# A change to a kernel

A Trainium2 kernel in raw Bass. Each change is traced through the code before it is run; then its result is given, and at the end why.

## The inputs

From the reference program:

~~~python
D_MODEL = 2048
BATCH = 1
SEQ = 256
DEPTH = 1
D_MIX = D_MODEL
SSM_WIDTH = D_MIX // 2
SSM_GROUP = 16
SSM_GROUPS = SSM_WIDTH // SSM_GROUP
SSM_STATE = 64
NSA_WIDTH = D_MIX - SSM_WIDTH
HEAD_DIM = 64
NSA_HEADS = NSA_WIDTH // HEAD_DIM
KV_HEADS = 4
Q_PER_KV = NSA_HEADS // KV_HEADS
KV_WIDTH = KV_HEADS * HEAD_DIM
CMP_BLOCK = 32
CMP_STRIDE = 16
CMP_HIDDEN = 256
SLC_BLOCK = 64
SLC_TOPK = 16
WINDOW = 512
Q_BLOCK = 128
SLC_Q_BLOCK = 64
REL_BUCKETS = 32
REL_MAX_DIST = 128
D_FF = 4 * D_MODEL
EPS = 1e-6
NEG = -1e30
FORCED_SCORE = 1e4
D_IN = SSM_WIDTH + NSA_WIDTH + 6 * KV_WIDTH + 3 * NSA_HEADS
kernel_name = "hymba_s5_nsa_hybrid_block"
~~~

The reference program's inputs, by name, type and shape:

~~~text
x: float32 [1, 256, 2048]
norm1_w: float32 [1, 2048]
w_in: float32 [1, 2048, 3632]
ssm_a_re: float32 [1, 64, 64]
ssm_a_im: float32 [1, 64, 64]
ssm_log_dt: float32 [1, 64]
ssm_b_re: float32 [1, 64, 64, 16]
ssm_b_im: float32 [1, 64, 64, 16]
ssm_c_re: float32 [1, 64, 16, 64]
ssm_c_im: float32 [1, 64, 16, 64]
ssm_d: float32 [1, 64, 16]
w_glu: float32 [1, 1024, 1024]
b_glu: float32 [1, 1024]
pe_ck: float32 [1, 32, 64]
w_ck1: float32 [1, 2048, 256]
w_ck2: float32 [1, 256, 64]
pe_cv: float32 [1, 32, 64]
w_cv1: float32 [1, 2048, 256]
w_cv2: float32 [1, 256, 64]
w_out: float32 [1, 2048, 2048]
norm2_w: float32 [1, 2048]
w_up: float32 [1, 2048, 8192]
w_down: float32 [1, 8192, 2048]
rel_table: float32 [32, 16]
norm_f_w: float32 [2048]
~~~

## The kernel

This version passes the check below. Parts that the changes do not touch are left out, as marked.

~~~python
import math
from contextlib import ExitStack
import numpy as np
import concourse.bass as bass
from concourse import mybir
SEQ, D = 256, 2048
TILES = SEQ // 128
KT = D // 128
HEADS, HD, KV = 16, 64, 4
D_IN = 3632
N_CMP, CMP_PAD = 15, 16
D_FF = 4 * D
FF_HALF = D_FF // 2
PAIRS, OCTETS = 32, 8
# ... lines 15 to 32 left out
def hybrid_layer(nc, x, w_in, w_glu, w_out, w_up, w_down, w_ck1, w_cv1, nf, params, bc, buckets, out):
# ... lines 34 to 65 left out
    with ctx:
        BASE = 16512
        K = 1024
        def at(name, shape, dt, off):
            return nc.alloc_sbuf_tensor_at(name, shape, dt, offset=BASE + int(off * K))
        def sem(name):
            return ctx.enter_context(nc.semaphore(name))
        raw = [at(f"raw{i}", [128, 2048], fp32, 8 * i) for i in range(SLOTS)]
        wlo = [at(f"wlo{i}", [128, 2048], f32r, 8 * i) for i in range(SLOTS)]
        whi = [at(f"whi{i}", [128, 2048], f32r, 32 + 8 * i) for i in range(2)]
# ... lines 76 to 84 stand in the diff
        lg = [at("logits0", [128, 2, 384], fp32, 108), at("logits1", [128, 2, 384], fp32, 152)]
        BL = at("b_T", [128, OCTETS, 2, 128], fp32, 96)
        CL = at("c_blocks", [128, 2, PAIRS, 32], fp32, 104)
        CS = [at(f"cos_sin{i}", [128, 2, 2, 256], fp32, 112 + 4 * i) for i in range(2)]
# ... lines 89 to 91 left out
        uT = at("u_T", [128, OCTETS, 256], fp32, 124)
        qT = at("q_T", [128, 8, 256], fp32, 132)
        junk = [at(f"junk{i}", [128, 1024], fp32, 124 + 4 * i) for i in range(2)]
        kdup = [at(f"k_dup{a}", [128, KV, 256], fp32, 140 + 4 * a) for a in range(2)]
        vrow = [at(f"v_rows{a}", [128, TILES, 256], fp32, 148 + 2 * a) for a in range(2)]
        kcat = at("k_cat", [128, 2 * KV * 128 + 8], fp32, 152)
        hrow = at("hidden_rows", [64, 512], fp32, 152)
        diag = at("row_scales", [128, TILES, 128], fp32, 140)
# ... lines 100 to 111 left out
        kcmp = small("k_cmp_T", [128, KV, 32])
        nmax = [small(f"neg_max{i}", [128, 4]) for i in range(2)]
        esum = [small(f"exp_sum{i}", [128, 4]) for i in range(2)]
        alpha = [small(f"alpha{i}", [128, 2, 4]) for i in range(2)]
        cst = small("cmp_stats", [128, 4, TILES * HEADS])
# ... lines 117 to 121 left out
        bias = at("bias_neg", [128, HEADS, 256], fp32, 164)
        biasc = at("bias_cmp_neg", [128, TILES, HEADS, CMP_PAD], fp32, 180)
        M = at("rot_prod", [128, 2, 2, 256], fp32, 182)
        W = at("rot_in", [128, 2, 256], fp32, 186)
# ... lines 126 to 132 stand in the diff
        brow = at("bias_row", [HEADS, BIAS_W], fp32, 198)
        lcmp = biasc[:, :, :, :].rearrange("p t h n -> p (t h) n")
        coef = at("coefs", [128, 12, PAIRS], fp32, 182)
# ... lines 136 to 139 left out
        parts = at("row_parts", [128, TILES, 4], fp32, 206.625)
# ... lines 141 to 148 left out
        ident = P("ident")
        tv = P("tv")
        G = [ctx.enter_context(nc.psum_tensor(f"gemm{i}", [128, 2, 512], fp32)) for i in range(2)]
        BU = [ctx.enter_context(nc.psum_tensor(f"bu{i}", [128, 2, 256], fp32)) for i in range(2)]
        OB = ctx.enter_context(nc.psum_tensor("o_bank", [128, 512], fp32))
        YB = ctx.enter_context(nc.psum_tensor("y_bank", [128, 512], fp32))
        hid_ps = OB[0:64, :]
        TB = [BU[0][:, :, :].rearrange("p a b -> p (a b)"), BU[1][:, :, :].rearrange("p a b -> p (a b)"),
# ... lines 157 to 164 stand in the diff
        hi_ready, lo_ready, piece_used = sem("hi_ready"), sem("lo_ready"), sem("piece_used")
        bias_row_ready, bias_out, bias_in, biasc_ready = (sem(n) for n in (
            "bias_row_ready", "bias_out", "bias_in", "biasc_ready"))
        bias_mm, zeroed, coef_step, coef_act = (sem(n) for n in ("bias_mm", "zeroed", "coef_step", "coef_act"))
        b_prod, b_blocks, b_T, b_T_out, c_blocks = (sem(n) for n in (
            "b_prod_done", "b_blocks_done", "b_T_done", "b_T_out", "c_blocks_done"))
        ss_ready, std_ready, rinv_ready, diag_ready = (sem(n) for n in (
            "ss_ready", "std_ready", "rinv_ready", "diag_ready"))
        own_sums = sem("own_sums")
        sum_ready, root_loaded = sem("sum_ready"), sem("root_loaded")
        h_tr, h_hi, h_lo = sem("h_tr"), sem("h_hi"), sem("h_lo")
        u_ready, kc_ready, q_ready, gate_ready, kv_ready = (sem(n) for n in (
            "u_ready", "kc_ready", "q_ready", "gate_ready", "kv_ready"))
        tab_work, tab_frac, tab_trig = sem("tab_work"), sem("tab_frac"), sem("tab_trig")
        bu_done, ssm_prod, ssm_rot, ssm_scan, ssm_back, ssm_state, y_done, y_out = (sem(n) for n in (
            "bu_done", "ssm_prod", "ssm_rot", "ssm_scan", "ssm_back", "ssm_state", "y_done", "y_out"))
# ... lines 181 to 192 stand in the diff
        relu_ready, sq_ready, mlp_hi, mlp_lo = (sem(n) for n in ("relu_ready", "sq_ready", "mlp_hi_done", "mlp_lo_done"))
        gained = sem("gained")
        fin_step, stored = sem("fin_step"), sem("stored")
        STEPS = []
        def pair_slot(k):
            if k % 2 == 0 and k // 2 + 1 < PAIRS // 2:
                STEPS.append(("tab", k // 2 + 1))
            if k % 2 == 1 and k // 2 + 1 < PAIRS // 2:
                STEPS.append(("trig", k // 2 + 1))
            if k + 1 < PAIRS:
                STEPS.append(("bu", k + 1))
            if k < PAIRS:
                STEPS.append(("rot", k))
                STEPS.append(("back", k))
            if 1 <= k <= PAIRS:
                STEPS.append(("state", k - 1))
            if k >= 2 and k - 2 < PAIRS:
                STEPS.append(("y", k - 2))
        slots = iter(range(PAIRS + 2))
        PROD = [("in", c) for c in range(5)] + [("gate", 0), ("in", 5), ("in", 6)]
        prod_no = {p: i for i, p in enumerate(PROD)}
# ... lines 214 to 216 left out
        SLOT_END = {("in", 4, 0): [("hidden", 0), ("hid_T", 0)],
                    ("in", 4, 1): [("hid_T_out", 0), ("cmp_kv", 0)], ("in", 4, 2): [("cmp_kv_out", 0)],
                    ("gate", 0, 0): [("cmp_l", 0)], ("in", 5, 0): [("cmp_l_out", 0), ("cmp_l", 1)],
# ... lines 220 to 228 stand in the diff
                break
            STEPS.extend([("split", s), ("product", s)])
            if kind != "cmp" and pending is not None:
                STEPS.append(("evac", pending))
                if pending == 0:
                    STEPS.append(("trig", 0))
                    STEPS.append(("bu", 0))
                if pending == 2:
                    STEPS.append(("flat", 0))
                pending = None
            STEPS.extend(AFTER.get((kind, c, g), []))
# ... lines 240 to 245 left out
            STEPS.extend(SLOT_END.get((kind, c, g), []))
        STEPS.append(("evac", pending))
        for k in slots:
            pair_slot(k)
        G0, O0 = first_piece[("glu", 0)], first_piece[("out", 0)]
        def split(s):
            STEPS.append(("split", s))
        AT_HEAD = {h: G0 + h - 2 for h in range(2, 6)}
        AT_HEAD.update({12: O0, 14: O0 + 1})
# ... lines 255 to 273 stand in the diff
                STEPS.append(("glu_mix", (h - 5) // 2))
            if h == HEADS:
# ... lines 276 to 282 stand in the diff
            STEPS.append(("product", s))
            if (s - O0) % 4 == 0:
                STEPS.append(("add", (s - O0) // 4 - 1))
        STEPS.append(("add", 3))
# ... lines 287 to 299 left out
        def _(sp):
# ... lines 301 to 315 left out
            def load_piece(s):
                kind, c, g = STREAM[s]
                src = source(kind, c, g)
                if s >= SLOTS:
                    sp.wait_ge(piece_used, s - SLOTS + 1)
                n = src.shape[1] * src.shape[2]
                dst = raw[s % SLOTS][:, 0:n].rearrange("p (k n) -> p k n", n=src.shape[2])
# ... lines 323 to 329 stand in the diff
                                         x_v[:, t, j * 1024:(j + 1) * 1024]).then_inc(x_in[2 * j + t], 16)
                load_piece(s)
                if s == 7:
                    sp.wait_ge(bias_out, 16)
                    sp.wait_ge(b_T_out, 4)
                    sp.wait_ge(c_blocks, 4)
                    sp.dma_start(bias[:, :, :], bass.AP(bias_dram.tensor, 127, [[BIAS_W, 128], [BIAS_PITCH, HEADS], [1, 256]])
                                 ).then_inc(bias_in, 16)
            sp.wait_ge(piece_used, first_piece[("glu", 1)] + 2)
            sp.dma_start(NF[:, :], nf.partition_broadcast(128)).then_inc(nf_in, 16)
            for f in range(2):
                up0 = N0 + 64 * f
                with sp.Fori(0, 8) as c:
                    for g in range(4):
                        slot = (up0 + g) % SLOTS
                        sp.wait_ge(piece_used, c * 4 + (up0 + g - SLOTS + 1))
# ... lines 346 to 349 left out
                with sp.Fori(0, 4) as c:
                    for g in range(8):
                        slot = (dn0 + g) % SLOTS
                        sp.wait_ge(piece_used, c * 8 + (dn0 + g - SLOTS + 1))
# ... lines 354 to 356 left out
            for t in range(TILES):
                for j in range(2):
                    sp.wait_ge(fin_step, 2 * t + j + 1)
                    cols = slice(1024 * j, 1024 * j + 1024)
                    sp.dma_start(out_v[:, t, cols], X[:, t, cols]).then_inc(stored, 16)
            sp.wait_ge(stored, 16 * 2 * TILES)
        @block.gpsimd
        def _(pool):
# ... lines 365 to 371 left out
            for i, (cc, bb) in enumerate(((10, 0), (11, 1), (10, 1), (11, 0))):
                pool.tensor_tensor(bprod[:, i, :, :], bcr[:, bb, :, :],
                                   coef[:, cc, :].unsqueeze(2).to_broadcast([128, PAIRS, 16]),
                                   ALU.mult).then_inc(b_prod, 1)
            def table_turns(h):
# ... lines 377 to 379 left out
                for j in range(2):
                    f = st[:, 1, 2 * h + j:2 * h + j + 1]
                    pool.tensor_scalar(turn[:, j, :], tv, f, 0.0, ALU.mult, ALU.add).then_inc(tab_work, 1)
                pool.wait_ge(tab_work, n + 2)
                pool.tensor_scalar(whole[:, :, :], turn[:, :, :], 1.0, MAGIC, ALU.mult, ALU.add).then_inc(tab_work, 1)
                pool.wait_ge(tab_work, n + 3)
                pool.tensor_scalar(whole[:, :, :], whole[:, :, :], -MAGIC, 1.0, ALU.add, ALU.mult).then_inc(tab_work, 1)
                pool.wait_ge(tab_work, n + 4)
                pool.tensor_tensor(turn[:, :, :], turn[:, :, :], whole[:, :, :], ALU.subtract).then_inc(tab_work, 1)
            def back_products(k):
# ... lines 390 to 396 left out
                for i in range(2):
                    pool.tensor_tensor(N[k % 2][:, i, :, :], Z[k % 2][:, :, :],
                                       cs[:, i, k % 2, :].unsqueeze(1).to_broadcast([128, 2, 256]),
                                       ALU.mult).then_inc(ssm_back, 1)
            for step, i in STEPS:
# ... lines 402 to 405 left out
                elif step == "c_blocks":
                    pool.wait_ge(h_tr, KT // 2)
                    pool.memset(vblk[:, :, :], 0.0).then_inc(cmp_zeroed, 1)
                    pool.memset(pcmp[:, :, :], 0.0).then_inc(cmp_zeroed, 1)
                elif step == "z":
                    for j in range(4):
# ... lines 412 to 427 stand in the diff
            act.dma_start(oh[:, :], buckets).then_inc(oh_in, 16)
            act.dma_start(bcr[:, :, :, :].rearrange("p a b c -> p (a b c)"), bc).then_inc(bc_in, 16)
            eps_ap = rs[:, 2, 0:1]
# ... lines 431 to 446 left out
            def split_hi(s, no, slot_value):
# ... lines 448 to 452 left out
                nc.scalar.activation(whi[no % 2][:, 0:n], raw[slot][:, 0:n], ACT.Copy).then_inc(hi_ready, 1)
# ... lines 454 to 462 left out
            nc.scalar.activation(brow[:, :], G[0][0:HEADS, 0, 0:BIAS_W], ACT.Copy, scale=-1.0).then_inc(bias_row_ready, 1)
            act.wait_ge(bias_row_ready, 1)
            act.dma_start(bass.AP(bias_dram.tensor, 0, [[BIAS_PITCH, HEADS], [BIAS_W + 1, 128], [1, BIAS_W]]),
                          brow[:, :].unsqueeze(1).to_broadcast([HEADS, 128, BIAS_W])).then_inc(bias_out, 16)
# ... lines 467 to 473 left out
            nc.scalar.activation(biasc[:, :, :, :], G[0][:, 1, :].rearrange("p (t n h) -> p t h n", t=2, n=CMP_PAD),
                                 ACT.Copy, scale=-1.0).then_inc(biasc_ready, 1)
            h_transposed(0, P("n1"))
            def evac(g):
# ... lines 478 to 488 left out
                elif c in (3, 4):
                    for j in range(2):
                        m = 4 * (c - 3) + 2 * j
                        nc.scalar.activation(qT[:, m:m + 2, :], b[:, j, :].rearrange("p (m t) -> p m t", m=2),
                                             ACT.Copy, scale=-(HD ** -0.5)).then_inc(q_ready, 1)
                elif c == 2:
                    compress_layout(act_copy, b, 0)
                else:
                    key_layout(act_copy, b, c - 5, 0)
                    nc.scalar.activation(vrow[c - 5][:, :, :], b[:, 1, :].rearrange("p (t n) -> p t n", t=2),
                                         ACT.Copy).then_inc(kv_ready, 1)
            def act_copy(dst, src, signal):
                nc.scalar.activation(dst, src, ACT.Copy).then_inc(signal, 1)
# ... lines 502 to 511 left out
            for step, i in STEPS:
# ... lines 513 to 525 left out
                elif step == "b_T":
                    for r in range(2):
                        for j in range(2):
                            act.wait_ge(b_T, 2 * r + j + 1)
                            nc.scalar.activation(BL[:, 4 * j:4 * j + 4, r, :],
                                                 BU[j][:, :, :].rearrange("p a (b n) -> p (a b) n", b=2),
                                                 ACT.Copy).then_inc(b_T_out, 1)
# ... lines 533 to 535 left out
                elif step == "hid_T_out":
# ... lines 537 to 539 left out
                    src = OB[:, 0:128].rearrange("p (j v n) -> p j v n", j=2, v=KV)
                    nc.scalar.activation(hidk[:, :, :, 0:CMP_PAD].rearrange("p j v n -> p (j v) n"),
                                         src.rearrange("p j v n -> p (j v) n"), ACT.Copy).then_inc(hid_ready, 1)
                    for j in range(2):
                        src = OB[:, 128 + 64 * j:192 + 64 * j].rearrange("p (v n) -> p v n", v=KV)
                        nc.scalar.activation(hidv[:, j, :, :, 0:CMP_PAD],
                                             src.unsqueeze(2).to_broadcast([128, KV, 4, CMP_PAD]),
                                             ACT.Copy).then_inc(hid_ready, 1)
                elif step == "cmp_kv_out":
                    act.wait_ge(cmp_kv, 2)
                    nc.scalar.activation(kcmp[:, :, :], kc_ps.rearrange("p (v n) -> p v n", v=KV),
                                         ACT.Copy).then_inc(cmp_kv_out, 1)
                elif step == "cmp_exp":
                    act.wait_ge(cmp_step, 4)
                    nc.scalar.activation(lcmp, lcmp, ACT.Exp, scale=-1.0).then_inc(cmp_exp, 1)
# ... lines 555 to 566 stand in the diff
                    nc.scalar.activation(v, v, ACT.Gelu_apprx_tanh).then_inc(z_ready, 1)
                elif step == "z":
                    for j in range(4):
                        act.wait_ge(z_ready, 4)
                        nc.scalar.activation(ZH[:, 2 * j:2 * j + 2, :], uT[:, 2 * j:2 * j + 2, :], ACT.Copy).then_inc(z_hi, 1)
                elif step == "glu_gate":
                    c = i
                    act.wait_ge(piece_used, G0 + 2 * c + 2)
                    for m in range(4):
                        n = 4 * c + m
                        nc.scalar.activation(mixv[c][:, m, :], G[1][:, m // 2, (m % 2) * 256:(m % 2 + 1) * 256],
                                             ACT.Sigmoid, bias=P("bglu")[:, n:n + 1]).then_inc(sg_ready, 1)
                elif step == "glu_mix":
                    c = i
# ... lines 581 to 588 stand in the diff
                        act.wait_ge(ss_ready, 2 + 2 * i + t)
                        square_sum(junk[0][:, 0:512], X[:, t, 512 * i:512 * i + 512], parts[:, t, i:i + 1])
                elif step == "qk":
                    h = i
                    for a in range(2):
                        for t in (1, 0):
                            j = 4 * h + 2 * a + (1 - t)
                            act.wait_ge(lg_ready, j + 1)
                            if h >= 2 and a == 0 and t == 1:
                                act.wait_ge(pT_done, 2 * (h - 1))
                                act.wait_ge(al_step, 2 * (h - 1))
                            cols = slice(0, 256) if t else slice(256, 384)
                            nc.scalar.activation(prob[h % 2][:, a, cols], lg[h % 2][:, a, cols], ACT.Exp, scale=-1.0,
                                                 bias=nmax[h % 2][:, 2 * a + t:2 * a + t + 1],
                                                 accum_out=esum[h % 2][:, 2 * a + t:2 * a + t + 1]
                                                 ).then_inc(exp_ready, 1)
                elif step == "pT":
                    act.wait_ge(pT_done, 2 * i + 1)
                    if i >= 2:
                        act.wait_ge(pv_done, i - 1)
                    nc.scalar.activation(pT[i % 2][:, 0, :], TB[0][:, 0:384], ACT.Copy).then_inc(pT_out, 1)
# ... lines 610 to 612 left out
            def mlp_split(i, base, j, per):
# ... lines 614 to 618 left out
                nc.scalar.activation(whi[no % 2][:, :], raw[slot][:, :], ACT.Copy).then_inc(hi_ready, 1)
# ... lines 620 to 631 left out
            def squared_hi(i, f, c, per, dst):
# ... lines 633 to 635 left out
                nc.scalar.activation(dst, SQ[c % 2][:, :, :], ACT.Copy).then_inc(mlp_hi, 1)
# ... lines 637 to 676 left out
            for j in range(2):
                v = X[:, 0, 1024 * j:1024 * j + 1024]
                nc.scalar.activation(v, v, ACT.Copy, scale=rs[:, 1, 0:1]).then_inc(fin_step, 1)
        @block.vector
        def _(dve):
# ... lines 682 to 766 left out
            def rotate_and_scan(k):
# ... lines 768 to 773 left out
                for i in range(2):
                    V.tensor_tensor(M[:, i, :, :], BU[k % 2][:, :, :],
                                    cs[:, i, k % 2, :].unsqueeze(1).to_broadcast([128, 2, 256]),
                                    ALU.mult).then_inc(ssm_prod, 1)
# ... lines 778 to 780 left out
                V.tensor_tensor(W[:, 0, :], M[:, 0, 0, :], M[:, 1, 1, :], ALU.add).then_inc(ssm_rot, 1)
# ... lines 782 to 784 left out
                for i in range(2):
                    dve.wait_ge(ssm_rot, 2 * k + i + 1)
                    V.tensor_tensor_scan(Z[k % 2][:, i, :], r, W[:, i, :], 0.0, ALU.mult, ALU.add).then_inc(ssm_scan, 1)
            def turned_states(k):
# ... lines 789 to 793 left out
                V.tensor_tensor(S[k % 2][:, 1, :], b[:, 0, 1, :], b[:, 1, 0, :], ALU.add).then_inc(ssm_state, 1)
            def octet_out(q):
                dve.wait_ge(y_done, 4 * q + 4)
                V.scalar_tensor_tensor(out=uT[:, q, :], in0=uT[:, q, :], scalar=P("d")[:, q:q + 1],
                                       in1=YB[:, (q % 2) * 256:(q % 2 + 1) * 256], op0=ALU.mult,
                                       op1=ALU.add).then_inc(y_out, 1)
            def dve_copy(dst, src, signal):
                V.tensor_copy(dst, src).then_inc(signal, 1)
            CM = [0]
            def cmp_link(ins):
                CM[0] += 1
                ins.then_inc(cmp_step, 1)
                dve.wait_ge(cmp_step, CM[0])
            TH = TILES * HEADS
            for step, i in STEPS:
# ... lines 809 to 825 left out
                elif step == "flat":
                    dve.wait_ge(kc_ready, 4)
                    dve.wait_ge(pads, 1)
                    for kind in range(2):
                        v = kcat[:, 512 * kind:512 * kind + 16]
                        win = bass.AP(v.tensor, v.offset, [list(v.ap[0]), [1, KT], [8, 64]])
                        V.tensor_tensor(flat[:, kind, :, :], win, P("pek" if kind == 0 else "pev").unsqueeze(2)
                                        .to_broadcast([128, KT, 64]), ALU.add).then_inc(flat_ready, 1)
# ... lines 834 to 840 left out
                elif step == "cmp_kv_out":
                    dve.wait_ge(cmp_zeroed, 2)
                    dve.wait_ge(cmp_kv_out, 1)
                    for r in range(4):
                        p = slice(32 * r, 32 * r + 32)
                        V.tensor_copy(vblk[p, :, HD * r:HD * r + HD], vc_ps[p, :, :]).then_inc(cmp_kv_out, 1)
                elif step == "cmp_l_out":
                    dve.wait_ge(cmp_logits, i + 1)
# ... lines 849 to 854 left out
                elif step == "cmp_p":
                    dve.wait_ge(cmp_exp, 1)
# ... lines 857 to 865 left out
                    cmp_link(V.tensor_tensor(pcmp[:, :, 0:CMP_PAD], lcmp,
                                             cst[:, 3, :].unsqueeze(2).to_broadcast([128, TH, CMP_PAD]), ALU.mult))
                elif step == "qk":
# ... lines 869 to 872 left out
                    if h >= 2:
                        dve.wait_ge(exp_ready, 4 * (h - 1))
                    for a in range(2):
                        for t in (1, 0):
                            cols = slice(0, 256) if t else slice(256, 384)
                            b = bias[:, h, :] if t else bias[:, h, 128:256]
                            V.tensor_tensor_reduce(out=lg[h % 2][:, a, cols], in0=G[0][:, a, cols], in1=b, scale=1.0,
                                                   scalar=3.0e38, op0=ALU.add, op1=ALU.min,
# ... lines 881 to 895 stand in the diff
                                    alpha[h % 2][:, 0, :].rearrange("p (a t) -> p a t", a=2), gv,
                                    ALU.mult).then_inc(al_step, 1)
                elif step == "glu_gate":
                    dve.wait_ge(sg_ready, 4 * i + 4)
                    V.tensor_tensor(mixv[i][:, :, :], mixv[i][:, :, :], uT[:, 4 * i:4 * i + 4, :],
                                    ALU.mult).then_inc(mix_ready, 1)
                elif step == "glu_mix":
                    dve.wait_ge(mix_hi, i + 1)
                    V.tensor_tensor(AL[:, 4 * i:4 * i + 4, :], mixv[i][:, :, :],
# ... lines 905 to 911 stand in the diff
                    if i == 0:
                        for q in range(4):
                            dve.wait_ge(x_in[q], 32)
# ... lines 915 to 930 stand in the diff
            def mlp_split(i, base, j, per):
                no = SP0 + (base - N0) + j
                dve.wait_ge(hi_ready, i * per + (no + 1))
# ... lines 934 to 936 left out
            def square(i, f, cc, per):
# ... lines 938 to 940 left out
                V.tensor_tensor(SQ[cc % 2][:, :, :], RT[cc % 2][:, :, :], RT[cc % 2][:, :, :],
                                ALU.mult).then_inc(sq_ready, 1)
# ... lines 943 to 945 left out
            def down_rows(i, f, cc, per, cols):
                dve.wait_ge(piece_used, i * (8 * per) + (N0 + 64 * f + 32 + 8 * cc + 8))
                bank = G[cc % 2]
                for t in range(TILES):
                    v = X[:, t, cols]
                    V.tensor_tensor(v, v, bank[:, t, :], ALU.add).then_inc(x_added, 1)
            def gain_rows(cc):
                dve.wait_ge(nf_in, 16)
                for t in range(TILES):
                    dve.wait_ge(ss_ready, 10 + 2 * cc + t + 1)
                    v = X[:, t, 512 * cc:512 * cc + 512]
                    V.tensor_tensor(v, v, NF[:, 512 * cc:512 * cc + 512], ALU.mult).then_inc(gained, 1)
# ... lines 958 to 997 left out
            for j in range(2):
                v = X[:, 1, 1024 * j:1024 * j + 1024]
                V.tensor_scalar(v, v, rs[:, 1, 1:2], None, ALU.mult).then_inc(fin_step, 1)
        @block.tensor
        def _(pe):
            T_ = nc.tensor
            def mm(o_, l, r, start, stop):
                return T_.matmul(o_, l, r, start=start, stop=stop, skip_group_check=True)
# ... lines 1006 to 1028 left out
            mm(G[0][0:HEADS, 0, 0:BIAS_W], table, oh[:, DIST_W:DIST_W + BIAS_W], True, True).then_inc(bias_mm, 1)
# ... lines 1030 to 1046 left out
            def row_tiles(s, no, ah, al, b, width, start, stop):
                wh, wl = whi[no % 2], wlo[s % SLOTS]
                for k in range(4):
                    for t in range(TILES):
                        w = slice(512 * k, 512 * k + 512) if width == 512 else slice(512 * k + 256, 512 * k + 512)
                        o_ = b[:, t, :] if width == 512 else b[:, 1, t * 256:(t + 1) * 256]
# ... lines 1053 to 1056 left out
            for step, i in STEPS:
                if step == "product":
# ... lines 1059 to 1085 left out
                    if kind == "out":
# ... lines 1087 to 1089 left out
                        if c == 1 and g == 0:
                            pe.wait_ge(lg_ready, 4 * HEADS)
                        if c >= 2 and g == 0:
                            pe.wait_ge(x_added, 2 * (c - 1))
                        if c == 0 and g >= 2:
                            pe.wait_ge(yt_lo, 4 * (g - 1))
                        pe.wait_ge(lo_ready, split_no[s] + 1)
                        row_tiles(s, split_no[s], lambda k: AH[:, 4 * g + k, :], lambda k: AL[:, 4 * g + k, :],
                                  G[(c + 1) % 2], 512, g == 0, g == 3).then_inc(piece_used, 1)
# ... lines 1099 to 1147 left out
                elif step == "y":
# ... lines 1149 to 1152 left out
                    if r == 0 and q >= 1:
                        pe.wait_ge(y_out, q)
                    o_ = YB[32 * r:32 * r + 32, (q % 2) * 256:(q % 2 + 1) * 256]
                    mm(o_, CL[:, 0, k, :], S[k % 2][:, 0, :], True, False)
                    mm(o_, CL[:, 1, k, :], S[k % 2][:, 1, :], False, True).then_inc(y_done, 1)
# ... lines 1158 to 1168 left out
                elif step == "cmp_l":
# ... lines 1170 to 1172 left out
                    else:
                        pe.wait_ge(cmp_step, 1)
                    for t in range(TILES):
                        for h in range(i, HEADS, 2):
                            p = slice(64 * i, 64 * i + 64)
                            col = (t * HEADS // 2 + h // 2) * CMP_PAD
                            last = mm(OB[:, col:col + CMP_PAD], qT[p, h // 2, t * 128:(t + 1) * 128],
                                      kcmp[p, h // 4, 0:CMP_PAD], True, True)
                    last.then_inc(cmp_logits, 1)
                elif step == "cmp_T":
                    pe.wait_ge(cmp_step, 9)
                    pe.wait_ge(kv_ready, 5)
                    for t in range(TILES):
                        for v in range(KV):
                            k0 = t * HEADS + 4 * v
# ... lines 1188 to 1222 stand in the diff
                        mm(G[0][:, a, 0:256], qT[p, h // 2, 128:256], kdup[a][p, v, :], True, True)
                        last = mm(G[0][:, a, 256:384], qT[p, h // 2, 0:128], kdup[a][p, v, 0:128], True, True)
                    last.then_inc(qk_done, 1)
                elif step == "pT":
                    h = i
                    if h == 0:
# ... lines 1229 to 1253 stand in the diff
                up0 = N0 + 64 * f
                sp0 = SP0 + 64 * f
                def up_chunk(i, c, per):
                    for g in range(4):
# ... lines 1258 to 1261 left out
                        weights_tiles(up0 + j, sp0 + j, 4 * g, G[c % 2], range(4), g == 0, g == 3).then_inc(piece_used, 1)
# ... lines 1263 to 1270 left out
                def down_chunk(i, c, per, last_up):
                    for g in range(8):
# ... lines 1273 to 1276 left out
                        row_tiles(up0 + j, sp0 + j, lambda k: MH[:, 4 * g + k, :], lambda k: ML[:, 4 * g + k, :],
                                  G[c % 2], 512, g == 0, g == 7).then_inc(piece_used, 1)
# ... lines 1279 to 1299 left out
def kernel(**inputs):
# ... lines 1301 to 1334 left out
    for name, v in arrays.items():
        feed["in_" + name] = np.ascontiguousarray(v)
        args.append(nc.dram_tensor("in_" + name, v.shape, mybir.dt.float32, kind="ExternalInput").ap())
# ... lines 1338 to 1341 left out
~~~

## The check

Each version is built for the chip and then run in the instruction-level simulator with its race detector on. The run must end, and the outputs must be finite and agree with the reference within bounds. A version can fail by a data race, a semaphore race, a deadlock, NaN or inf, wrong values, a read of memory that it has not written, or a refusal by the build. The simulator fills memory that was never written with NaN and refuses most reads of bytes that still belong to an earlier tile. The race detector takes semaphore waits and drains, with what follows from them, as order. Queue order serves between TensorE's matmuls and transposes, except in the row-tile case below; on another engine it does not order a compute instruction's write after an earlier compute instruction's read, whatever the distance. It also counts as data races, when nothing orders them, two engines on one PSUM bank and 32-partition quadrant, reads included; two matmuls from different row tiles of one tiling mode into one bank and quadrant; and two Pool instructions in which different Q7 cores both read or both write the same 16 partitions, the cores being counted from each operand's start partition. A wait on an engine's compute instruction covers its earlier compute instructions. Most reads of SBUF or PSUM bytes last written under another tensor's name are refused, padding included.

## Change 1, to the kernel above

~~~diff
--- before.py
+++ after.py
@@ -76,9 +76,9 @@
         AH = at("act_hi", [128, KT, 256], f32r, 48)
         AL = at("act_lo", [128, KT, 256], f32r, 64)
         X = at("x_rows", [128, TILES, D], fp32, 80)
-        ynsa = at("y_nsa", [128, TILES, 1024], fp32, 80)
+        dg = [at(f"gate_diag{i}", [128, 4, 128], fp32, 80 + 2 * i) for i in range(2)]
         vblk = at("v_cmp_blocks", [128, KV, 256], fp32, 88)
-        pcT = at("p_cmp_T", [128, TILES * KV, 128], fp32, 92)
+        pcT = at("p_cmp_T", [128, KV, TILES, 128], fp32, 92)
         pcmp = at("p_cmp", [128, TILES * HEADS, 32], fp32, 92)
         prob = [at(f"prob{i}", [128, 2, 384], fp32, 96 + 3 * i) for i in range(2)]
         pT = [at(f"prob_T{i}", [128, 2, 384], fp32, 102 + 3 * i) for i in range(2)]
@@ -126,7 +126,6 @@
         Z = [at(f"scan{i}", [128, 2, 256], fp32, 188 + 2 * i) for i in range(2)]
         N = [at(f"back_prod{i}", [128, 2, 2, 256], fp32, 192 + 4 * i) for i in range(2)]
         S = [at(f"state{i}", [128, 2, 256], fp32, 200 + 2 * i) for i in range(2)]
-        T = [at(f"o_scaled{i}", [128, 2, TILES, HD], fp32, 204 + i) for i in range(2)]
         ZH = at("z_hi", [128, OCTETS, 256], f32r, 182)
         ZL = at("z_lo", [128, OCTETS, 256], f32r, 190)
         oh = at("buckets", [BUCKETS + 1, DIST_W + BIAS_W + HEADS], fp32, 192)
@@ -157,8 +156,7 @@
               OB[:, :], YB[:, :]]
         kc_ps = OB[:, 0:128]
         vc_ps = OB[:, 128:384].rearrange("p (v d) -> p v d", v=KV)
-        CMP_O = [G[0][:, 0, :], G[0][:, 1, :], OB[:, :], G[0][:, 0, :]]
-        o_ps = OB[:, 0:256].rearrange("p (a t d) -> p a t d", a=2, t=2)
+        YT = [OB[:, 0:256], YB[:, 0:256]]
         piece_in = [sem(f"piece_in{i}") for i in range(SLOTS)]
         x_in = [sem(f"x_in{i}") for i in range(4)]
         par_in, bc_in, oh_in, nf_in = (sem(n) for n in ("par_in", "bc_in", "oh_in", "nf_in"))
@@ -181,12 +179,12 @@
         hidv_zero, cmp_zeroed = sem("hidv_zero"), sem("cmp_zeroed")
         flat_ready, hrow_ready, hid_T, pads = (sem(n) for n in ("flat_ready", "hrow_ready", "hid_T", "pads_zeroed"))
         hid_ready, cmp_kv, cmp_kv_out = (sem(n) for n in ("hid_ready", "cmp_kv", "cmp_kv_out"))
-        cmp_logits, cmp_step, cmp_exp, cmp_T, cmp_T_out, cmp_o, cmp_o_out = (sem(n) for n in (
-            "cmp_logits", "cmp_step", "cmp_exp", "cmp_T", "cmp_T_out", "cmp_o", "cmp_o_out"))
+        cmp_logits, cmp_step, cmp_exp, cmp_T, cmp_T_out = (sem(n) for n in (
+            "cmp_logits", "cmp_step", "cmp_exp", "cmp_T", "cmp_T_out"))
         qk_done, lg_ready, exp_ready, pT_done, pT_out, pv_done = (sem(n) for n in (
             "qk_done", "lg_ready", "exp_ready", "pT_done", "pT_out", "pv_done"))
-        al_step, o_scaled, y_added = sem("al_step"), sem("o_scaled_done"), sem("y_added")
-        yt_done, yt_hi, yt_lo = sem("yt_done"), sem("yt_hi"), sem("yt_lo")
+        al_step, diag_out = sem("al_step"), sem("gate_diag_out")
+        yt_hi, yt_lo = sem("yt_hi"), sem("yt_lo")
         z_ready, z_hi, z_lo = sem("z_ready"), sem("z_hi_done"), sem("z_lo_done")
         sg_ready, mix_ready, mix_hi, mix_lo = (sem(n) for n in ("sg_ready", "mix_ready", "mix_hi", "mix_lo"))
         x_added = sem("x_added")
@@ -220,9 +218,8 @@
                     ("in", 5, 1): [("cmp_l_out", 1), ("cmp_min", 0)],
                     ("in", 5, 2): [("cmp_exp", 0), ("cmp_p", 0)],
                     ("in", 6, 0): [("cmp_T", 0)],
-                    ("in", 6, 1): [("cmp_T_out", 0), ("cmp_o", 0), ("cmp_o", 1), ("cmp_o", 2)],
-                    ("in", 6, 2): [("cmp_o_out", 0), ("cmp_o_out", 1), ("cmp_o_out", 2), ("cmp_o", 3)],
-                    ("in", 6, 3): [("cmp_o_out", 3), ("gelu", 0), ("gelu", 1), ("gelu", 2)]}
+                    ("in", 6, 1): [("cmp_T_out", 0)],
+                    ("in", 6, 3): [("gelu", 0), ("gelu", 1), ("gelu", 2)]}
         pending = None
         for s, (kind, c, g) in enumerate(STREAM):
             if kind == "glu":
@@ -255,19 +252,22 @@
         STEPS.append(("gelu", 3))
         STEPS.append(("qk", 0))
         STEPS.append(("z", 0))
+        STEPS.append(("alpha", 0))
         for h in range(1, HEADS + 2):
             if h + 1 in AT_HEAD:
                 split(AT_HEAD[h + 1])
             if h < HEADS:
                 STEPS.append(("qk", h))
+            if h >= 2:
+                STEPS.append(("pv", h - 2))
+            if h >= 3 and h % 2 == 1:
+                STEPS.append(("yT", (h - 3) // 2))
+            if h in AT_HEAD:
+                STEPS.append(("product", AT_HEAD[h]))
             if h <= HEADS:
                 STEPS.append(("pT", h - 1))
-            if h >= 2:
-                STEPS.append(("pv", h - 2))
-            if h >= 5 and h % 2 == 1:
-                STEPS.append(("yT", (h - 5) // 2))
-            if h in AT_HEAD:
-                STEPS.append(("product", AT_HEAD[h]))
+            if h < HEADS:
+                STEPS.append(("alpha", h))
             if h in (4, 6):
                 STEPS.append(("glu_gate", (h - 4) // 2))
             if h in (5, 7):
@@ -276,7 +276,6 @@
                 split(O0 + 2)
         STEPS.append(("product", O0 + 2))
         split(O0 + 3)
-        STEPS.append(("yT", 7))
         STEPS.append(("product", O0 + 3))
         for s in range(O0 + 4, O0 + 16):
             split(s)
@@ -323,7 +322,7 @@
                 sp.dma_start(dst, src).then_inc(piece_in[s % SLOTS], 16)
             for s in range(N0):
                 if s == O0 + 4:
-                    sp.wait_ge(yt_done, 8)
+                    sp.wait_ge(pv_done, HEADS)
                     for j in range(2):
                         for t in range(TILES):
                             sp.dma_start(X[:, t, j * 1024:(j + 1) * 1024],
@@ -412,16 +411,13 @@
                         pool.wait_ge(z_hi, j + 1)
                         pool.tensor_tensor(ZL[:, 2 * j:2 * j + 2, :], uT[:, 2 * j:2 * j + 2, :],
                                            ZH[:, 2 * j:2 * j + 2, :].bitcast(fp32), ALU.subtract).then_inc(z_lo, 1)
-                elif step == "pv":
-                    h = i
-                    for a in range(2):
-                        pool.wait_ge(o_scaled, h + 1)
-                        if a:
-                            pool.wait_ge(y_added, 2 * h + 1)
-                        y = ynsa[:, :, h * HD:(h + 1) * HD]
-                        if h == 0 and a == 0:
-                            pool.wait_ge(cmp_o_out, 4)
-                        pool.tensor_tensor(y, y, T[h % 2][:, a, :, :], ALU.add).then_inc(y_added, 1)
+                elif step == "alpha":
+                    pool.wait_ge(al_step, 2 * i + 2)
+                    if i >= 2:
+                        pool.wait_ge(pT_done, 2 * (i - 1))
+                    pool.tensor_tensor(dg[i % 2][:, :, :], ident.unsqueeze(1).to_broadcast([128, 4, 128]),
+                                       alpha[i % 2][:, 1, :].unsqueeze(2).to_broadcast([128, 4, 128]),
+                                       ALU.mult).then_inc(diag_out, 1)
         @block.scalar
         def _(act):
             act.dma_start(par[:, :], params).then_inc(par_in, 16)
@@ -555,12 +551,8 @@
                 elif step == "cmp_T_out":
                     act.wait_ge(cmp_T, 1)
                     for t in range(TILES):
-                        nc.scalar.activation(pcT[:, 4 * t:4 * t + 4, :], G[0][:, t, :].rearrange("p (k q) -> p k q", q=128),
+                        nc.scalar.activation(pcT[:, :, t, :], G[0][:, t, :].rearrange("p (k q) -> p k q", q=128),
                                              ACT.Copy).then_inc(cmp_T_out, 1)
-                elif step == "cmp_o_out":
-                    act.wait_ge(cmp_o, i + 1)
-                    nc.scalar.activation(ynsa[:, i // 2, 512 * (i % 2):512 * (i % 2) + 512], CMP_O[i],
-                                         ACT.Copy).then_inc(cmp_o_out, 1)
                 elif step == "gelu":
                     act.wait_ge(y_out, 2 * i + 2)
                     v = uT[:, 2 * i:2 * i + 2, :]
@@ -581,8 +573,8 @@
                     act.wait_ge(mix_ready, c + 1)
                     nc.scalar.activation(AH[:, 4 * c:4 * c + 4, :], mixv[c][:, :, :], ACT.Copy).then_inc(mix_hi, 1)
                 elif step == "yT":
-                    act.wait_ge(yt_done, i + 1)
-                    nc.scalar.activation(AH[:, 8 + i, :], YB[:, 0:256], ACT.Copy).then_inc(yt_hi, 1)
+                    act.wait_ge(pv_done, 2 * i + 2)
+                    nc.scalar.activation(AH[:, 8 + i, :], YT[i % 2], ACT.Copy).then_inc(yt_hi, 1)
                 elif step == "add":
                     for t in range(TILES):
                         act.wait_ge(x_added, 2 * i + t + 1)
@@ -881,15 +873,16 @@
                                                    accum_out=nmax[h % 2][:, 2 * a + t:2 * a + t + 1]
                                                    ).then_inc(lg_ready, 1)
                 elif step == "pT":
+                    dve.wait_ge(pT_done, 2 * i + 2)
+                    if i >= 2:
+                        dve.wait_ge(pv_done, i - 1)
+                    V.tensor_copy(pT[i % 2][:, 1, :], TB[1][:, 0:384]).then_inc(pT_out, 1)
+                elif step == "alpha":
                     h = i
                     dve.wait_ge(exp_ready, 4 * h + 4)
                     if h >= 2:
-                        dve.wait_ge(o_scaled, h - 1)
+                        dve.wait_ge(diag_out, h - 1)
                     V.reciprocal(alpha[h % 2][:, 0, :], esum[h % 2][:, :]).then_inc(al_step, 1)
-                    dve.wait_ge(pT_done, 2 * h + 2)
-                    if h >= 2:
-                        dve.wait_ge(pv_done, h - 1)
-                    V.tensor_copy(pT[h % 2][:, 1, :], TB[1][:, 0:384]).then_inc(pT_out, 1)
                     dve.wait_ge(al_step, 2 * h + 1)
                     gv = gates[:, :, 3 * h + 1:3 * h + 3].rearrange("p t a -> p a t")
                     V.tensor_tensor(alpha[h % 2][:, 1, :].rearrange("p (a t) -> p a t", a=2),
@@ -905,7 +898,7 @@
                                     AH[:, 4 * i:4 * i + 4, :].bitcast(fp32), ALU.subtract).then_inc(mix_lo, 1)
                 elif step == "yT":
                     dve.wait_ge(yt_hi, i + 1)
-                    V.tensor_tensor(AL[:, 8 + i, :], YB[:, 0:256], AH[:, 8 + i, :].bitcast(fp32),
+                    V.tensor_tensor(AL[:, 8 + i, :], YT[i % 2], AH[:, 8 + i, :].bitcast(fp32),
                                     ALU.subtract).then_inc(yt_lo, 1)
                 elif step == "add":
                     dve.wait_ge(piece_used, O0 + 4 * i + 4)
@@ -915,16 +908,6 @@
                     for t in range(TILES):
                         v = X[:, t, 512 * i:512 * i + 512]
                         V.tensor_tensor(v, v, G[(i + 1) % 2][:, t, :], ALU.add).then_inc(x_added, 1)
-                elif step == "pv":
-                    h = i
-                    dve.wait_ge(pv_done, h + 1)
-                    dve.wait_ge(al_step, 2 * h + 2)
-                    if h >= 2:
-                        dve.wait_ge(y_added, 2 * (h - 1))
-                    V.tensor_tensor(T[h % 2][:, :, :, :].rearrange("p a t d -> p (a t) d"),
-                                    o_ps[:, :, :, :].rearrange("p a t d -> p (a t) d"),
-                                    alpha[h % 2][:, 1, :].unsqueeze(2).to_broadcast([128, 4, HD]),
-                                    ALU.mult).then_inc(o_scaled, 1)
             dve.wait_ge(ss_ready, 2 + 8)
             row_scales(1, 4)
             h_transposed(1, P("n2"))
@@ -1188,35 +1171,18 @@
                             last = T_.transpose(G[0][:, t, v * 128:(v + 1) * 128],
                                                 pcmp[:, k0:k0 + 4, :].rearrange("p h n -> p (h n)"), ident)
                     last.then_inc(cmp_T, 1)
-                elif step == "cmp_o":
-                    pe.wait_ge(cmp_T_out, 2)
-                    if i == 3:
-                        pe.wait_ge(cmp_o_out, 1)
-                    for j in range(2):
-                        v = 2 * (i % 2) + j
-                        last = mm(CMP_O[i][:, j * 256:(j + 1) * 256], pcT[:, (i // 2) * KV + v, :], vblk[:, v, :], True, True)
-                    last.then_inc(cmp_o, 1)
                 elif step == "hid_T":
                     pe.wait_ge(hrow_ready, 1)
                     for j in range(4):
                         last = T_.transpose(OB[:, 64 * j:64 * j + 64], hrow[:, 128 * j:128 * j + 128],
                                             ident[0:64, 0:64])
                     last.then_inc(hid_T, 1)
-                elif step == "yT":
-                    if i == 0:
-                        pe.wait_ge(y_out, OCTETS)
-                    else:
-                        pe.wait_ge(yt_lo, i)
-                    pe.wait_ge(y_added, 4 * i + 4)
-                    for t in range(TILES):
-                        last = T_.transpose(YB[:, t * 128:(t + 1) * 128], ynsa[:, t, i * 128:(i + 1) * 128], ident)
-                    last.then_inc(yt_done, 1)
                 elif step == "qk":
                     h, v = i, i // 4
                     p = slice(64 * (h % 2), 64 * (h % 2) + 64)
                     if h == 0:
                         pe.wait_ge(kv_ready, 10)
-                        pe.wait_ge(cmp_o_out, 4)
+                        pe.wait_ge(cmp_T_out, 2)
                     else:
                         pe.wait_ge(lg_ready, 4 * h)
                     for a in range(2):
@@ -1229,25 +1195,32 @@
                         pe.wait_ge(ssm_prod, 2 * PAIRS)
                     else:
                         pe.wait_ge(pT_out, 2 * h)
+                    pe.wait_ge(diag_out, h + 1)
                     for a in range(2):
-                        pe.wait_ge(exp_ready, 4 * h + 2 * a + 2)
-                        for j in range(3):
-                            last = T_.transpose(TB[a][:, j * 128:(j + 1) * 128],
-                                                prob[h % 2][:, a, j * 128:(j + 1) * 128], ident)
+                        for j, (src, t) in enumerate(((2, 0), (0, 1), (1, 1))):
+                            last = mm(TB[a][:, j * 128:(j + 1) * 128], prob[h % 2][:, a, src * 128:(src + 1) * 128],
+                                      dg[h % 2][:, 2 * a + t, :], True, True)
                         last.then_inc(pT_done, 1)
                 elif step == "pv":
-                    h, v = i, i // 4
+                    h, v, pair = i, i // 4, i // 2
+                    y = YT[pair % 2]
+                    if h % 2 == 0:
+                        if pair == 0:
+                            pe.wait_ge(cmp_T_out, 2)
+                            pe.wait_ge(cmp_step, 2)
+                        elif pair == 1:
+                            pe.wait_ge(y_out, OCTETS)
+                        else:
+                            pe.wait_ge(yt_lo, pair - 1)
+                        mm(y, vblk[:, v, 128 * (pair % 2):128 * (pair % 2) + 128],
+                           pcT[:, v, :, :].rearrange("p t q -> p (t q)"), True, False)
                     pe.wait_ge(pT_out, 2 * h + 2)
-                    if h == 0:
-                        pe.wait_ge(cmp_o_out, 4)
-                    else:
-                        pe.wait_ge(o_scaled, h)
+                    o_ = y[64 * (h % 2):64 * (h % 2) + 64, :]
                     for a in range(2):
-                        vv = vrow[a]
                         cols = slice(v * HD, (v + 1) * HD)
-                        mm(o_ps[:, a, 1, :], pT[h % 2][:, a, 0:128], vv[:, 0, cols], True, False)
-                        mm(o_ps[:, a, 1, :], pT[h % 2][:, a, 128:256], vv[:, 1, cols], False, True)
-                        last = mm(o_ps[:, a, 0, :], pT[h % 2][:, a, 256:384], vv[:, 0, cols], True, True)
+                        mm(o_, vrow[a][:, 0, cols], pT[h % 2][:, a, 0:256], False, False)
+                        last = mm(o_[:, 128:256], vrow[a][:, 1, cols], pT[h % 2][:, a, 256:384], False,
+                                  a == 1 and h % 2 == 1)
                     last.then_inc(pv_done, 1)
             norm_transposes(1)
             for f in range(2):
~~~

### Trace

1. The hunks in order.
 - Tensors: `ynsa` (offset 80) goes; `dg[0..1]` come at 80 and 82, 4*128*4 = 2048 bytes each. `pcT` becomes [128, KV, TILES, 128] at 92.
 - `T` (`o_scaled`, 204) goes.
 - PSUM views: `CMP_O` and `o_ps` go; `YT = [OB[:, 0:256], YB[:, 0:256]]`.
 - Semaphores: `cmp_o`, `cmp_o_out`, `o_scaled`, `y_added`, `yt_done` go; `diag_out` comes.
 - SLOT_END loses the `cmp_o` steps.
 - Head loop: `alpha` added; the order is now qk, pv, yT, product, pT, alpha, glu_gate. The late `yT` 7 goes.
 - SP: the `X` load waits `pv_done` 16.
 - Pool: builds `dg` from `ident` and `alpha`.
 - ScalarE: `pcT` layout; `cmp_o_out` goes; `yT` reads `YT`.
 - VectorE: `alpha` split from `pT`; `yT` reads `YT`; `pv` goes.
 - PE: `cmp_o` and `yT` go; `pT` multiplies by `dg`; `pv` accumulates into `YT`.

2. Is the arithmetic of the new `pT` right? `mm(TB[a]..., prob[...], dg[...])` is `prob.T @ diag`, so out[k, q] = prob[q, k] * alpha[q]. The blocks (2,0), (0,1), (1,1) give: keys 0-127 for queries 0-127, keys 0-127 for queries 128-255, keys 128-255 for queries 128-255. Then `pT[:, a, 0:256]` against `vrow[a][:, 0, cols]` and `pT[:, a, 256:384]` against `vrow[a][:, 1, cols]` into `o_[:, 128:256]` is the causal product. The values agree.

3. Does the accumulation in `YT` start properly? On an even head, the compressed product writes 128 partitions x 256 columns with start True, which clears the bank's bits and sets its own columns. Both heads then add with start False, each on its 64 partitions. The row tile is full (K = 128). `vblk[:, v, 128*(pair%2):...]` picks heads 2*(pair%2) and the next within group v, matching the `r` layout of `vblk`. `stop` is missing on columns 0:128 at the end, but `mm` passes `skip_group_check=True`, and the Trainium skill's PSUM page says `last_mm` has no observable effect on hardware. This closes.

4. Are `OB` and `YB` free when rewritten? Pair 0 waits `cmp_step` 2, and PE passed `cmp_step` 9 in `cmp_T`. Pair 1 waits `y_out` 8. Pair 2 waits `yt_lo` 1, so `OB` has been read by both engines; pair 7 waits `yt_lo` 6, the last reader of `YB`. Closed by `pe.wait_ge(yt_lo, pair - 1)`.

5. Reuse of the two-slot buffers, head h.
 - `dg[h%2]`: Pool waits `pT_done` 2(h-1), the end of pT(h-2).
 - `alpha[h%2]`: VectorE waits `diag_out` h-1, the end of Pool's alpha(h-2).
 - `esum`: ScalarE waits `al_step` 2(h-1), both writes of alpha(h-2).
 - `prob`: `pT_done` 2(h-1).
 - `pT`: `pv_done` h-1.
 - PE's removed `exp_ready` wait is implied by `diag_out` h+1, behind `al_step` 2h+2, behind `exp_ready` 4h+4.
 All hold at h = 2, 8 and 15.

6. Space at 80-96 KiB: `dg` 80-84, `vblk` 88-92, `pcT` 92-96; `X` overlays all of it (2*2048*4 = 16384 bytes). SP's wait on `pv_done` 16 covers PE's earlier reads of the three. `dg` is written whole before each read. Closed.

7. Does the new step order admit every wait? First trips. h = 1: PE runs qk 1, then pT 0, which waits `diag_out` 1; VectorE's alpha 0 stands before its qk 1, and Pool's z before its alpha 0, so pT 0 proceeds. h = 2: PE runs qk 2, pv 0 (waits `pT_out` 2, from iteration 1), product G0, pT 1. Nothing blocks there. h = 3: product G0+1 before pT 2, into the same `G[1]` group; its split was queued in iteration 2.

8. h = 4, where the product now precedes pT. `AT_HEAD = {h: G0 + h - 2 ...}` gives product G0+2, and the gate step `("glu_gate", (h - 4) // 2)` gives glu_gate 0. ScalarE's `act.wait_ge(piece_used, G0 + 2 * c + 2)` shows that chunk 0 is pieces G0 and G0+1, and chunk 1 is G0+2 and G0+3. Both chunks are read from `G[1][:, m // 2, (m % 2) * 256:(m % 2 + 1) * 256]`, m = 0..3, that is all of both banks of `G[1]`. So product G0+2 overwrites what glu_gate 0 reads.

9. Must product G0+2 wait for glu_gate 0? The wait lines of the product step for "glu" are left out (1059 to 1085). The unchanged version passes with the race detector on, so some wait must order ScalarE's reads of `G[1]` before this write; whichever semaphore it uses, its increment follows ScalarE's glu_gate 0 (`sg_ready` is the natural one). The diff does not alter that part.

10. Where does ScalarE reach glu_gate 0? Its order in iteration 4 is: split, qk 4, pT 3, glu_gate 0. Its pT 3 starts with `act.wait_ge(pT_done, 2 * i + 1)`, value 7. `pT_done` 7 comes only from PE's pT 3. PE's order in iteration 4 is now qk 4, pv 2, product G0+2, pT 3.

11. The cycle: PE product G0+2 waits for ScalarE's glu_gate 0; ScalarE stands at pT 3, waiting for `pT_done` 7; PE issues pT 3 only after product G0+2. Could ScalarE get past? Its stream is in order, so no. Could PE? A later instruction does not pass a sequencer wait. In the former order, PE issued pT 3 ahead of the product, so ScalarE passed pT 3 and reached the gate. Moving the product up lost that.

12. Could an earlier event release the product? glu_gate 0 exists only once in STEPS, at h = 4 after `("pT", h - 1)`. If no wait existed, the write would race with the reads of `G[1]`, but that contradicts the passing version.

13. The remaining places. Out product g = 2 waits `yt_lo` 4 and g = 3 waits 8; yT 7 now sits at h = 17, before both, so these would be met. qk 0 waits `cmp_T_out` 2, which frees `G[0]`. `pT_out` is incremented by two engines, but PE's pT h waits 2h, so their rounds do not mix.

14. Weighing: data flow, accumulation and slot reuse hold. The cycle at head step 4 does not depend on timing; it is met on every schedule, before any output is written. The forecast is a deadlock between PE and ScalarE, with VectorE and Pool then starved behind them.

Verdict before the run: it deadlocks (chance of passing: 4 in 100).

### Result

The version deadlocked.

~~~text
DeadlockException: Deadlock detected!
simulate(): machine quiescent with 5 timeline(s) still parked — deadlock:
  Core 0: PE waits for ACT, ACT waits for PE.
  The program has branches, so an instruction said to be still to come may never run.
  Core 0: PE is stuck at I-5535 (EventSemaphore, just before kernel.py:988): sg_ready (Sem181) is 0 and must be >= 4. ACT I-1202 (Activation, kernel.py:569) would add 1, but comes 3 instructions after I-1199, where ACT is stuck; 7 more instructions would add to it.
  Core 0: ACT is stuck at I-1199 (EventSemaphore, just before kernel.py:601): pT_done (Sem171) is 6 and must be >= 7. PE I-5588 (Matmult, kernel.py:988) would add 1, but comes 52 instructions after I-5535, where PE is stuck; 25 more instructions would add to it.
  Core 0: PL is stuck at I-802 (EventSemaphore, just before kernel.py:418): al_step (Sem174) is 8 and must be >= 10. DVE I-2799 (Reciprocal, kernel.py:885) would add 1, but comes 3 instructions after I-2795, where DVE is stuck; 23 more instructions would add to it.
  Core 0: DVE is stuck at I-2795 (EventSemaphore, just before kernel.py:879): pT_done (Sem171) is 6 and must be >= 8. PE I-5588 (Matmult, kernel.py:988) would add 1, but comes 52 instructions after I-5535, where PE is stuck; 25 more instructions would add to it.
  Core 0: SP is stuck at I-221 (DMACopy, kernel.py:322): piece_used (Sem114) is 35 and must be >= 36. PE I-5583 (Matmult, kernel.py:988) would add 1, but comes 48 instructions after I-5535, where PE is stuck; 113 more instructions would add to it.
~~~

## Trying a fix

Step 11 found this cycle: PE at `sg_ready` 0 of 4 is product G0+2 waiting for glu_gate 0, and ACT at `pT_done` 6 of 7 is pT 3. The repair must let PE issue pT 3 before that product.

~~~diff
--- before.py
+++ after.py
@@ -263,8 +263,8 @@
             if h >= 3 and h % 2 == 1:
                 STEPS.append(("yT", (h - 3) // 2))
+            if h <= HEADS:
+                STEPS.append(("pT", h - 1))
             if h in AT_HEAD:
                 STEPS.append(("product", AT_HEAD[h]))
-            if h <= HEADS:
-                STEPS.append(("pT", h - 1))
             if h < HEADS:
                 STEPS.append(("alpha", h))
~~~

PE now issues pT 3 first; its own waits, `pT_out` 6 and `diag_out` 4, are met by steps of iteration 3. ScalarE then passes pT 3, runs glu_gate 0 and raises `sg_ready` to 4. The splits need products of earlier iterations only, and glu_gate 1 follows G0+3 by an iteration. No buffer, count or wait changes. The remaining risk is a hidden fault in later heads or in left-out lines, judged small. Chance of passing: 88 in 100.

The patched version passed the check.

The run confirms that issuing pT 3 before product G0+2 ends the deadlock, and that the later heads and the left-out waits hold; it was not run on a chip. The patch cures the fault and gives up the product's place ahead of pT. "The repair must let PE issue pT 3 before that product" is too strong: by the printed waits, glu_gate 0 before pT 3 also breaks the cycle (not run). The forecast on the splits guessed at left-out waits.

## Why change 1 failed

The deciding rule comes from the code and the message: waits on two in-order streams that form a cycle never end. Before the change, the gate position and `AT_HEAD` were the same, but pT 3 preceded the product on PE, which protected these lines. A chip would hang too; the Trainium skill's hang-debugging page lists unsatisfiable semaphore waits as a cause.

The trace in hindsight. The forecast of a deadlock was right. Steps 8 to 11 decided it, and they hold.

Step 9 rested on left-out lines (1059 to 1085): it inferred the product's wait from the earlier pass and called `sg_ready` "the natural one". The message confirms `sg_ready` at 4 or more. Step 12 leaned on the same inference.

The data-flow and reuse claims for later heads, and step 13's later waits, were not reached by the failing run. The patched version ran through them and passed.

To carry over. When a step list shared by several engines is reordered, list for each moved step the wait it meets and the step that supplies it. Then check on the supplying engine that no earlier step needs, directly or through other engines, something the moved step now precedes.
